# Two-layer conditioned backbone: attention with convolution, gated recurrence, and MLPs

A Trainium2 kernel in Tile, and a series of changes to it. Each change is traced through the code, then its result is given.

The kernel keeps the residual `x` in SBUF and runs an attention-plus-convolution layer, an MLP, a gated recurrent layer and a second MLP over 640 tokens. Projection weights stream in by DMA through `wp`, are split into high and low F32R parts by ScalarE and VectorE, and `product` sums three matmul terms per block into `P2` banks. In the attention phase a loop over five block pairs writes scores into the sixteen `S_all` slots, applies the softmax and turns the probabilities into values that overwrite `qh` and `ql`, while `filler` and `conv_step` interleave modulation and convolution generators. Tiles share slots by tag; a tile takes its slot at its first write, after the last access of the slot's earlier tile. Semaphores generated from the tracked reads and writes order the engines.

## The inputs

The reference program's inputs, by name, type and shape:

~~~text
x_prompt: float32 [1, 128, 1024]
x_sample: float32 [1, 512, 1024]
c: float32 [1, 1024]
cache_k: float32 [1, 1, 128, 2, 64]
cache_v: float32 [1, 1, 128, 2, 64]
state_lru: float32 [1, 1, 2, 1024]
c_ctx: float32 [1024]
w_mod: float32 [2, 1024, 6144]
b_mod: float32 [2, 6144]
norm_mix: float32 [2, 1024]
norm_ffn: float32 [2, 1024]
w_ff1: float32 [2, 1024, 4096]
w_ff2: float32 [2, 4096, 1024]
att_in: float32 [1, 1024, 1792]
att_out: float32 [1, 1024, 1024]
att_sink: float32 [1, 8]
conv_w: float32 [1, 31, 512]
conv_b: float32 [1, 512]
conv_norm_g: float32 [1, 512]
conv_norm_b: float32 [1, 512]
lru_in: float32 [1, 1024, 2048]
lru_out: float32 [1, 1024, 1024]
lru_conv_w: float32 [1, 4, 1024]
lru_conv_b: float32 [1, 1024]
lru_wa: float32 [1, 2, 8, 128, 128]
lru_ba: float32 [1, 2, 1024]
lru_wx: float32 [1, 2, 8, 128, 128]
lru_bx: float32 [1, 2, 1024]
lru_lam: float32 [1, 2, 1024]
final_norm: float32 [1024]
~~~

## The kernel

This version passes the check below.

~~~python
from contextlib import ExitStack
from itertools import count
import numpy as np
import concourse.bass as bass
import concourse.tile as tile
from concourse import mybir
from concourse._compat import with_exitstack
F32 = mybir.dt.float32
F32R = mybir.dt.float32r
AF = mybir.ActivationFunctionType
ALU = mybir.AluOpType
PSUM = bass.MemoryType.PSUM
VEC = {}
_o = 0
for _n, _w in [("cond", 16), ("norm_mix", 16), ("norm_ffn", 16), ("final_norm", 8), ("b_mod", 96),
               ("conv_w", 124), ("conv_b", 4), ("cn_g", 4), ("cn_b", 4), ("lconv_w", 32), ("lconv_b", 8),
               ("ba", 16), ("bx", 16), ("lam", 16), ("state", 16), ("sink", 8)]:
    VEC[_n] = (_o, _o + _w)
    _o += _w
NVEC = _o
KSLOT = {0: (0, 3), 1: (0, 4), 2: (1, 5), 3: (2, 5)}
MSLOT = {0: (3, 6), 1: (1, 5), 2: (1, 5), 3: (0, 3)}
SLOT = [0, 1, 3, 4]
SWAP16 = [(i + 16) % 32 for i in range(32)]
XW = 644
def hy(v):
    return v.rearrange("p (h t) -> p h t", h=2)
@with_exitstack
def backbone(ctx, tc, vecs, xT, wmod, w_att, w_ao, w_ff1, w_ff2, w_li, w_lo, w_lg, kcT, vc,
             ident_d, mask_d, rope_d, yo, nkT, nvT, nst):
    nc = tc.nc
    const = ctx.enter_context(tc.tile_pool(name="const", bufs=1))
    wp = ctx.enter_context(tc.tile_pool(name="wp", bufs=1))
    hp = ctx.enter_context(tc.tile_pool(name="hp", bufs=1))
    banks = {}
    def psum(n2, n1):
        if banks:
            banks["st"].close()
        st = banks["st"] = ctx.enter_context(ExitStack())
        for k, n in ((2, n2), (1, n1)):
            if n:
                banks[k] = st.enter_context(tc.tile_pool(name=f"ps{k}", bufs=n, space=PSUM, reuse_waits="tile"))
    def P2():
        return banks[2].tile([128, 2, 512], F32, name="p2", tag="p2")
    def P1():
        return banks[1].tile([128, 512], F32, name="p1", tag="p1")
    psum(2, 4)
    def f32(ap):
        return ap.bitcast(F32)
    def sub_lo(out, full, hi):
        nc.vector.tensor_tensor(out, full, f32(hi), op=ALU.subtract)
    vt = const.tile([128, NVEC], F32, name="vt")
    nc.sync.dma_start(vt, vecs)
    def V(name):
        a, b = VEC[name]
        return vt[:, a:b]
    ident = const.tile([128, 128], F32, name="ident")
    ones = const.tile([128, 128], F32, name="ones")
    nc.vector.memset(ones, 1.0)
    x = const.tile([128, 8, 2, 320], F32, name="x")
    R = const.tile([128, 2, 320], F32, name="R")
    def weights(ap, offset=4000):
        with tc.high_priority(offset=offset):
            raw = wp.tile([128, 1024], F32, name="wraw", tag="wraw", bufs=3)
            nc.sync.dma_start(raw, ap)
            hi = wp.tile([128, 1024], F32R, name="whi", tag="whi", bufs=3)
            nc.scalar.activation(hi, raw, AF.Copy)
            lo = wp.tile([128, 1024], F32R, name="wlo", tag="wlo", bufs=3)
            sub_lo(lo, raw, hi)
        return hi, lo
    def product(p, wh, wl, cols, rhs, wa=320, wb=320):
        n = len(cols)
        for i, (c, (rh, rl)) in enumerate(zip(cols, rhs)):
            s, e = i == 0, i == n - 1
            cs = slice(c * 128, c * 128 + 128)
            a, b = p[:, 0, 0:wa], p[:, 1, 0:wb]
            mm = nc.tensor.matmul
            mm(a, wh[:, cs], rh[:, 0, 0:wa], start=s, stop=False)
            mm(a, wh[:, cs], rl[:, 0, 0:wa], start=False, stop=False)
            mm(b, wh[:, cs], rh[:, 1, 0:wb], start=s, stop=False)
            mm(b, wh[:, cs], rl[:, 1, 0:wb], start=False, stop=False)
            mm(a, wl[:, cs], rh[:, 0, 0:wa], start=False, stop=e)
            mm(b, wl[:, cs], rh[:, 1, 0:wb], start=False, stop=e)
    def add_gated(n, p, gate):
        for s, (a, b) in enumerate(((0, 256), (256, 320))):
            v = x[:, n, :, a:b]
            nc.vector.scalar_tensor_tensor(v, p[:, :, a:b], gate[:, n, s:s + 1], v, op0=ALU.mult, op1=ALU.add)
    def newton(v, r, t):
        nc.scalar.activation(t, v, AF.Sqrt)
        nc.vector.reciprocal(r, t)
        nc.scalar.activation(t, r, AF.Square)
        nc.vector.scalar_tensor_tensor(t, t, -0.5, v, op0=ALU.mult, op1=ALU.mult)
        nc.vector.scalar_tensor_tensor(r, t, 1.5, r, op0=ALU.add, op1=ALU.mult)
    SEG = ((0, 256), (256, 320))
    NM = 3
    TUNE = 6, 3, 5, 3, 9
    class Norm:
        def __init__(self, pool, S=None, shift=None):
            self.pool, self.n, self.S, self.later = pool, 0, S, []
            self.hh = hp.tile([128, 8, 2, 322], F32R if S is not None else F32, name="hh", tag="hh")
            if S is not None:
                self.hl = hp.tile([128, 8, 2, 322], F32R, name="hl", tag="hl")
            if shift is not None:
                self.shift(shift)
        def shift(self, v):
            nc.vector.tensor_copy(self.hh[:, :, 0, 320:322], v)
            sub_lo(self.hl[:, :, 0, 320:322], v, self.hh[:, :, 0, 320:322])
        def add(self, kt):
            self.scaled(kt)
            self.square(kt)
        def scaled(self, kt):
            S, hh = self.S, self.hh
            if S is None:
                f = hh[:, kt].rearrange("p h t -> p (h t)")
                for o, (a, b) in zip((hy(f[:, 0:512]), hy(f[:, 512:640])), SEG):
                    nc.scalar.activation(o, x[:, kt, :, a:b], AF.Copy, scale=V("final_norm")[:, kt:kt + 1])
            else:
                xs = self.pool.tile([128, 2, 320], F32, name="xs", tag="t", bufs=4)
                for s, (a, b) in enumerate(SEG):
                    nc.scalar.activation(hh[:, kt, :, a:b], x[:, kt, :, a:b], AF.Copy, scale=S[:, kt, s:s + 1])
                    nc.vector.tensor_scalar(xs[:, :, a:b], x[:, kt, :, a:b], S[:, kt, s:s + 1], None, op0=ALU.mult)
                sub_lo(self.hl[:, kt, :, 0:320], xs, hh[:, kt, :, 0:320])
        def square(self, kt):
            sq = self.pool.tile([128, 640], F32, name="sq", tag="t", bufs=4)
            nc.scalar.activation(sq, x[:, kt].rearrange("p h t -> p (h t)"), AF.Square)
            self.n += 1
            if self.n == 1:
                self.acc = sq
            elif self.n < 8:
                nc.vector.tensor_tensor(self.acc, self.acc, sq, op=ALU.add)
            else:
                self.last = sq
        def rstd(self):
            st = P1()
            for b in range(5):
                for i, t in enumerate((self.acc, self.last)):
                    o = (b // 2) * 320 + (b % 2) * 128
                    for rows, c in ([(slice(0, 128), t[:, o:o + 128])] if b < 4 else
                                    [(slice(0, 64), t[:, 256:320]), (slice(64, 128), t[:, 576:640])]):
                        nc.tensor.matmul(st[rows, b:b + 1], c, ones[:, 0:1], start=(i == 0), stop=(i == 1))
            v, r, t = (const.tile([128, 5], F32, name=n) for n in ("nv", "nr", "nt"))
            nc.vector.tensor_scalar(v, st[:, 0:5], 1.0 / 1024, 1e-6, op0=ALU.mult, op1=ALU.add)
            newton(v, r, t)
            return r
        def finish(self, pool):
            if self.later is None:
                return
            nc.vector.tensor_tensor(self.acc, self.acc, self.last, op=ALU.add)
            p = P2()
            for h in range(2):
                nc.tensor.matmul(p[:, h, 0:320], ones, self.acc[:, h * 320:h * 320 + 320], start=True, stop=True)
            v, t = (pool.tile([128, 2, 320], F32, name=n, tag="t", bufs=4) for n in ("nv", "nt"))
            nc.vector.tensor_scalar(v, p[:, :, 0:320], 1.0 / 1024, 1e-6, op0=ALU.mult, op1=ALU.add)
            newton(v, R, t)
            for f in self.later:
                f()
            self.later = None
        def then(self, f):
            if self.later is None:
                f()
            else:
                self.later.append(f)
        def rhs(self):
            return [(self.hh[:, k], self.hl[:, k]) for k in range(8)]
    def normed(out, p):
        for o, (a, b) in out:
            nc.vector.tensor_tensor(o, p[:, :, a:b], R[:, :, a:b], op=ALU.mult)
        bs = const.tile([128, 2], F32, name="bs", tag="bs", bufs=8)
        nc.vector.tensor_copy(bs, p[:, 0, 320:322])
        return bs
    def pairs(hh, hl, ks):
        return [(hh[:, k], hl[:, k]) for k in ks]
    mods = ExitStack()
    mp = mods.enter_context(tc.tile_pool(name="mp", bufs=1))
    base = mp.tile([128, 8, 32], F32, name="base")
    nc.gpsimd.memset(base, 0.0)
    sg = const.tile([128, 8, 2], F32, name="sg")
    cv = V("cond").rearrange("p (k s) -> p k s", s=2)
    nc.scalar.activation(sg, cv, AF.Sigmoid)
    nc.vector.tensor_tensor(base[:, :, 0:2], sg, cv, op=ALU.mult)
    MOD, SC = {}, {}
    def mod_tile(l, g):
        MOD[l, g] = const.tile([128, 16, 2], F32, name=f"mod{l}{g}")
        return P1()
    def mod_mm(p, raw, half, kt):
        for q in range(4):
            nc.tensor.matmul(p[32 * q:32 * q + 32, half * 256:half * 256 + 256], base[:, kt],
                             raw[:, q * 256:q * 256 + 256], start=(kt == 0), stop=(kt == 7))
    def mod_finish(l, g, half, p, pool):
        t = pool.tile([128, 256], F32, name="mt", tag="mt", bufs=1)
        nc.vector.transpose(out=t, in_=p[:, half * 256:half * 256 + 256])
        tv = t.rearrange("p (c j) -> p c j", j=32)
        m = MOD[l, g][:, half * 8:half * 8 + 8]
        o = (l * 3 + g) * 16 + half * 8
        nc.vector.tensor_tensor(m, tv[:, :, 0:2], V("b_mod")[:, o:o + 8, None].to_broadcast([128, 8, 2]), op=ALU.add)
        if (g, half) in ((0, 1), (2, 0)):
            nm = V("norm_mix" if g == 0 else "norm_ffn")[:, l * 8:l * 8 + 8, None].to_broadcast([128, 8, 2])
            s = const.tile([128, 8, 2], F32, name=f"sc{l}{g}")
            nc.vector.scalar_tensor_tensor(s, m, 1.0, nm, op0=ALU.add, op1=ALU.mult)
            SC[l, g] = s
    def mod_gen(l, g, pool):
        p = mod_tile(l, g)
        for half in (1, 0):
            for kt in range(8):
                raw = pool.tile([128, 1024], F32, name="mraw", tag="mraw", bufs=NM)
                nc.sync.dma_start(raw, wmod[l, g, half, kt])
                mod_mm(p, raw, half, kt)
                if kt == 7:
                    mod_finish(l, g, half, p, pool)
                yield
    fill = []
    def filler(n):
        while n and fill:
            try:
                next(fill[0])
                n -= 1
            except StopIteration:
                fill.pop(0)
    att = ExitStack()
    ap_ = att.enter_context(tc.tile_pool(name="ap", bufs=1, reuse_waits="tile"))
    inner = att.enter_context(ExitStack())
    bp = inner.enter_context(tc.tile_pool(name="bp", bufs=1, reuse_waits="tile"))
    p0 = mod_tile(0, 0)
    def first_mods(half):
        for kt in range(8):
            raw = (bp.tile([128, 1024], F32, name="mraw", tag="m", bufs=3) if kt % 2 else
                   wp.tile([128, 1024], F32, name="wraw", tag="wraw", bufs=3))
            nc.sync.dma_start(raw, wmod[0, 0, half, kt])
            mod_mm(p0, raw, half, kt)
        mod_finish(0, 0, half, p0, mp)
    first_mods(1)
    early = []
    for k in range(0, 8, 2):
        nc.sync.dma_start(x[:, k:k + 2].rearrange("p k h t -> p k (h t)"), xT[:, k:k + 2])
        if k == 6:
            early.append(weights(w_att[0], 0))
    nm = Norm(ap_, SC[0, 0])
    for k in range(8):
        nm.scaled(k)
    first_mods(0)
    for i in range(1, 3):
        early.append(weights(w_att[i], 0))
    nc.sync.dma_start(ident, ident_d)
    for k in range(8):
        nm.square(k)
    nm.shift(MOD[0, 0][:, 0:8])
    mask = bp.tile([128, 768], F32, name="mask")
    rope = bp.tile([128, 2, 512], F32, name="rope")
    kc = ap_.tile([128, 128], F32, name="kc", tag="t", bufs=4)
    vcs = ap_.tile([128, 128], F32, name="vcs", tag="t", bufs=4)
    nc.sync.dma_start(mask, mask_d)
    nc.sync.dma_start(rope, rope_d)
    nc.sync.dma_start(kc, kcT)
    nc.sync.dma_start(vcs, vc)
    qh = ap_.tile([128, 4, 640], F32R, name="qh")
    ql = ap_.tile([128, 4, 640], F32R, name="ql")
    kh = bp.tile([128, 2, 768], F32R, name="kh")
    kl = bp.tile([128, 2, 768], F32R, name="kl")
    vv = bp.tile([128, 6, 128], F32, name="vv")
    for v in (kh, kl):
        for kv in range(2):
            nc.gpsimd.memset(f32(v[64 - kv * 64:128 - kv * 64, kv]), 0.0)
    def keys(o, src):
        w = src.shape[1]
        for kv in range(2):
            r = slice(kv * 64, kv * 64 + 64)
            nc.scalar.activation(kh[r, kv, o:o + w], src[r], AF.Copy)
            sub_lo(kl[r, kv, o:o + w], src[r], kh[r, kv, o:o + w])
    keys(256, kc)
    nc.scalar.activation(vv[:, 2], vcs, AF.Copy)
    def att_unit(i, rhs):
        wh, wl = early[i] if i < len(early) else weights(w_att[i])
        p = P2()
        product(p, wh, wl, range(8), rhs, wa=322 if i else 320)
        if i == 0:
            o = p[:, 0, 320:322]
            for c, (rh, rl) in enumerate(rhs):
                cs = slice(c * 128, c * 128 + 128)
                sh, sl = rh[:, 0, 320:322], rl[:, 0, 320:322]
                nc.tensor.matmul(o, wh[:, cs], sh, start=(c == 0), stop=False)
                nc.tensor.matmul(o, wh[:, cs], sl, start=False, stop=False)
                nc.tensor.matmul(o, wl[:, cs], sh, start=False, stop=(c == 7))
        nm.finish(ap_)
        return p
    rhs = nm.rhs()
    U, Z = [], []
    def lat(t, o=0):
        return t[:, o:o + 512].rearrange("p (h t) -> p h t", h=2)
    def cxt(t, o):
        return t[:, o:o + 128].rearrange("p (h t) -> p h t", h=2)
    def conv_gen(j):
        z = Z[j]
        u = U[j]
        wv = V("conv_w")[:, j * 31:j * 31 + 31]
        nc.vector.tensor_scalar(z, u[:, 0:655], wv[:, 0:1], V("conv_b")[:, j:j + 1], op0=ALU.mult, op1=ALU.add)
        yield
        for k in range(1, 31):
            nc.vector.scalar_tensor_tensor(z, u[:, k:k + 655], wv[:, k:k + 1], z, op0=ALU.mult, op1=ALU.add)
            yield
    cwh = const.tile([128, 31], F32R, name="cwh")
    cwl = const.tile([128, 31], F32, name="cwl")
    nc.vector.tensor_copy(cwh, V("conv_w")[:, 93:124])
    sub_lo(cwl, V("conv_w")[:, 93:124], cwh)
    def conv_mm():
        uh, ul = U[3]
        pz = P2()
        pz = [pz[:, 0], pz[:, 1]]
        for k in range(31):
            dg = bp.tile([128, 2, 128], F32R, name="dg", tag="dg", bufs=2)
            for i, w in enumerate((f32(cwh), cwl)):
                nc.scalar.activation(dg[:, i], ident, AF.Copy, scale=w[:, k:k + 1])
            for i, (d, u) in enumerate(((0, uh), (0, ul), (1, uh))):
                for p, o in zip(pz, (0, 327)):
                    nc.tensor.matmul(p[:, 0:328], dg[:, d], u[:, o + k:o + k + 328],
                                     start=(k + i == 0), stop=(k == 30 and i == 2))
            if k == 30:
                for p, a, b, o in zip(pz, (0, 328), (328, 655), (0, 1)):
                    nc.scalar.activation(Z[3][:, a:b], p[:, o:o + b - a], AF.Identity, bias=V("conv_b")[:, 3:4])
            yield
    convs = []
    def conv_step(n):
        while n and convs:
            try:
                next(convs[0])
                n -= 1
            except StopIteration:
                convs.pop(0)
    def conv_in(j):
        pa = att_unit(2 * j, rhs)
        pg = att_unit(2 * j + 1, rhs)
        ta = ap_.tile([128, 2, 320], F32, name="ta", tag="t", bufs=4)
        ba = normed([(ta, (0, 320))], pa)
        sgm = ap_.tile([128, 2, 320], F32, name="sgm", tag="t", bufs=4)
        bg = normed([(sgm, (0, 320))], pg)
        for q, (a, b) in enumerate(SEG):
            nc.scalar.activation(sgm[:, :, a:b], sgm[:, :, a:b], AF.Sigmoid, bias=bg[:, q:q + 1])
        v = [(ta[:, :, a:b], ba[:, q:q + 1], sgm[:, :, a:b]) for q, (a, b) in enumerate(SEG)]
        us = [ap_.tile([128, 685], F32R if j == 3 else F32, name="u", tag="u", bufs=5) for _ in range(1 + j // 3)]
        for u in us:
            for a, b in ((0, 15), (527, 542), (670, 685)):
                nc.gpsimd.memset(f32(u[:, a:b]) if j == 3 else u[:, a:b], 0.0)
        for i, (x0, b0, g0) in enumerate(v):
            if j < 3:
                o = lat(us[0], 15) if i == 0 else cxt(us[0], 542)
                nc.vector.scalar_tensor_tensor(o, x0, b0, g0, op0=ALU.add, op1=ALU.mult)
            else:
                nc.vector.scalar_tensor_tensor(x0, x0, b0, g0, op0=ALU.add, op1=ALU.mult)
                oh, ol = (lat(u, 15) if i == 0 else cxt(u, 542) for u in us)
                nc.scalar.activation(oh, x0, AF.Copy)
                sub_lo(ol, x0, oh)
        Z.append(ap_.tile([128, 655], F32, name=f"z{j}"))
        if j < 3:
            U.append(us[0])
            convs.append(conv_gen(j))
        else:
            U.append(us)
    def unpack(p):
        t = ap_.tile([128, 640], F32, name="qkv", tag="t", bufs=4)
        bs = normed([(lat(t), SEG[0]), (cxt(t, 512), SEG[1])], p)
        for q, (a, b) in enumerate(((0, 512), (512, 640))):
            nc.scalar.activation(t[:, a:b], t[:, a:b], AF.Identity, bias=bs[:, q:q + 1])
        return t
    def rotate(t):
        t1 = bp.tile([128, 512], F32, name="rt1", tag="m", bufs=3)
        nc.vector.stream_shuffle(t1, t[:, 0:512], SWAP16)
        nc.vector.tensor_tensor(t1, t1, rope[:, 1], op=ALU.mult)
        nc.vector.tensor_tensor(t[:, 0:512], t[:, 0:512], rope[:, 0], op=ALU.mult)
        nc.vector.tensor_tensor(t[:, 0:512], t[:, 0:512], t1, op=ALU.add)
    def key():
        t = unpack(att_unit(8, rhs))
        nc.sync.dma_start(nkT, t[:, 512:640])
        keys(640, t[:, 512:640])
        rotate(t)
        keys(0, t[:, 0:256])
        keys(384, t[:, 256:512])
    def value():
        t = unpack(att_unit(9, rhs))
        nc.sync.dma_start(nvT, t[:, 512:640])
        return t
    def turn(t):
        p = P2()
        for b in range(5):
            nc.tensor.transpose(p[:, b // 4, (b % 4) * 128:(b % 4) * 128 + 128], t[:, b * 128:b * 128 + 128], ident)
        pv = p.rearrange("p k (s d) -> p k s d", d=128)
        for k, i, s0, s1 in ((0, 0, 0, 2), (0, 2, 3, 5), (1, 0, 5, 6)):
            nc.scalar.activation(vv[:, s0:s1], pv[:, k, i:i + s1 - s0], AF.Copy)
    def query(c):
        t = unpack(att_unit(10 + c, rhs))
        rotate(t)
        nc.scalar.activation(qh[:, c], t, AF.Copy)
        sub_lo(ql[:, c], t, qh[:, c])
    conv_in(0)
    conv_in(1)
    key()
    v = value()
    query(0)
    query(1)
    turn(v)
    query(2)
    query(3)
    conv_in(2)
    conv_in(3)
    fill.append(mod_gen(0, 1, mp))
    sink = V("sink")
    S_all = [hp.tile([128, 8, 512], F32, name="S", tag=t) for t in ("hl", "hh")]
    slot = count()
    class Block:
        def __init__(self, n, kv):
            self.n, self.kv = n, kv
            if n < 4:
                (k0, k1), (m0, m1) = KSLOT[n], MSLOT[n]
                self.K = kh[:, kv, k0 * 128:k1 * 128], kl[:, kv, k0 * 128:k1 * 128]
                self.vs = list(range(k0, k1))
            else:
                m0, m1 = 0, 1
                self.K = kh[:, kv, 640:768], kl[:, kv, 640:768]
                self.vs = [5]
            self.N = 128 * (m1 - m0)
            self.mask = mask[:, m0 * 128:m1 * 128]
            self.qs = slice(n * 128, n * 128 + 128)
        def scores(self):
            qs, N, kv = self.qs, self.N, self.kv
            KH, KL = self.K
            self.mx = bp.tile([128, 4], F32, name="mx", tag="mx", bufs=2)
            self.ss = bp.tile([128, 4], F32, name="ss", tag="ss", bufs=2)
            self.es = bp.tile([128, 4], F32, name="es", tag="es", bufs=2)
            self.S = []
            for g in range(4):
                p = P1()
                o = p[:, 0:N]
                nc.tensor.matmul(o, qh[:, g, qs], KH, start=True, stop=False)
                nc.tensor.matmul(o, qh[:, g, qs], KL, start=False, stop=False)
                nc.tensor.matmul(o, ql[:, g, qs], KH, start=False, stop=True)
                i = next(slot) % 16
                s = S_all[i // 8][:, i % 8]
                nc.vector.tensor_tensor_reduce(out=s[:, :N], in0=o, in1=self.mask, scale=0.125,
                                               scalar=sink[:, kv * 4 + g:kv * 4 + g + 1],
                                               op0=ALU.add, op1=ALU.max, accum_out=self.mx[:, g:g + 1])
                self.S.append(s)
        def softmax(self):
            N, kv, mx, ss, es, S = self.N, self.kv, self.mx, self.ss, self.es, self.S
            nc.vector.tensor_scalar(mx, mx, -1.0, None, op0=ALU.mult)
            nc.vector.tensor_tensor(es, sink[:, kv * 4:kv * 4 + 4], mx, op=ALU.add)
            for g in range(4):
                nc.scalar.activation(S[g][:, :N], S[g][:, :N], AF.Exp, bias=mx[:, g:g + 1], scale=1.0,
                                     accum_out=ss[:, g:g + 1])
            nc.scalar.activation(es, es, AF.Exp)
            nc.vector.tensor_tensor(ss, ss, es, op=ALU.add)
            nc.vector.reciprocal(ss, ss)
            for g in range(4):
                nc.scalar.activation(S[g][:, :N], S[g][:, :N], AF.Copy, scale=ss[:, g:g + 1])
    def emit_values(n):
        pair = blocks[n]
        pav = P1()
        vs = pair[0].vs
        for j, sl in enumerate(vs):
            th = bp.tile([128, 2, 512], F32, name="th", tag="m", bufs=3)
            pt = P2()
            for b in pair:
                for g in range(4):
                    nc.tensor.transpose(pt[:, b.kv, g * 128:g * 128 + 128], b.S[g][:, j * 128:j * 128 + 128], ident)
            nc.scalar.activation(th, pt, AF.Copy)
            for b in pair:
                c = slice(b.kv * 64, b.kv * 64 + 64)
                nc.tensor.matmul(pav[c], vv[:, sl, c], th[:, b.kv], start=(j == 0), stop=(j == len(vs) - 1))
        pv4 = pav.rearrange("p (g t) -> p g t", g=4)
        qs = pair[0].qs
        nc.scalar.activation(qh[:, :, qs], pv4, AF.Copy)
        sub_lo(ql[:, :, qs], pv4, qh[:, :, qs])
    cm = []
    def layer_norm():
        zs = ((0, 512), (527, 655))
        zb = lambda b: 527 if b == 4 else b * 128
        def total(t):
            acc = ap_.tile([128, 685], F32, name="zsum", tag="u", bufs=5)
            nc.vector.tensor_tensor(acc[:, 0:655], t[0], t[1], op=ALU.add)
            for v in t[2:]:
                nc.vector.tensor_tensor(acc[:, 0:655], acc[:, 0:655], v, op=ALU.add)
            return acc
        acc = total(Z)
        yield
        pm = [P1(), P1()]
        for p, (a, b) in zip(pm, zs):
            nc.tensor.matmul(p[:, 0:b - a], ones, acc[:, a:b], start=True, stop=True)
        SQ = []
        for j in range(4):
            for p, (a, b) in zip(pm, zs):
                nc.vector.scalar_tensor_tensor(Z[j][:, a:b], p[:, 0:b - a], -1.0 / 512, Z[j][:, a:b],
                                               op0=ALU.mult, op1=ALU.add)
            sq = ap_.tile([128, 685], F32, name="zsq", tag="u", bufs=5)
            nc.scalar.activation(sq[:, 0:655], Z[j], AF.Square)
            SQ.append(sq)
            if j:
                nc.vector.tensor_tensor(SQ[0][:, 0:655], SQ[0][:, 0:655], sq[:, 0:655], op=ALU.add)
        yield
        pv = [P1(), P1()]
        v = ap_.tile([128, 640], F32, name="lv", tag="t", bufs=4)
        r = ap_.tile([128, 640], F32, name="lr", tag="t", bufs=4)
        t = ap_.tile([128, 640], F32, name="lt", tag="t", bufs=4)
        for p, (a, b), o in zip(pv, zs, (0, 512)):
            nc.tensor.matmul(p[:, 0:b - a], ones, SQ[0][:, a:b], start=True, stop=True)
            nc.vector.tensor_scalar(v[:, o:o + b - a], p[:, 0:b - a], 1.0 / 512, 1e-6, op0=ALU.mult, op1=ALU.add)
        newton(v, r, t)
        yield
        mhl = hp.tile([128, 2, 4, 2, 320], F32R, name="mhl", tag="hh")
        mh, ml = mhl[:, 0], mhl[:, 1]
        cm.extend(pairs(mh, ml, range(4)))
        for j in range(4):
            s32 = ap_.tile([128, 2, 320], F32, name="s32", tag="t", bufs=4)
            for o, (a, b), (c0, c1) in zip((0, 512), zs, SEG):
                zv = Z[j][:, a:b]
                nc.vector.tensor_tensor(zv, zv, r[:, o:o + b - a], op=ALU.mult)
                nc.scalar.activation(s32[:, :, c0:c1], hy(zv), AF.Silu,
                                     bias=V("cn_b")[:, j:j + 1], scale=V("cn_g")[:, j:j + 1])
            nc.scalar.activation(mh[:, j], s32, AF.Copy)
            sub_lo(ml[:, j], s32, mh[:, j])
    blocks = [[Block(n, kv) for kv in range(2)] for n in (4, 0, 1, 2, 3)]
    def out_proj(w, i, rhs, add):
        wh, wl = weights(w[i])
        for h in range(2):
            p = P2()
            product(p, wh, wl, [2 * k + h for k in range(4)], rhs)
            add(2 * (i % 4) + h, p)
    def add_plain(n, p):
        for h, a, b, xh, xa in ((0, 0, 256, 0, 0), (0, 256, 320, 1, 0), (1, 0, 192, 1, 64)):
            v = x[:, n, xh, xa:xa + b - a]
            nc.vector.scalar_tensor_tensor(v, p[:, h, a:b], G[:, n, 0:1], v, op0=ALU.mult, op1=ALU.add)
        v = x[:, n, :, 256:320]
        nc.vector.scalar_tensor_tensor(v, hy(p[:, 1, 192:320]), G[:, n, 1:2], v, op0=ALU.mult, op1=ALU.add)
    qr = [(hy(qh[:, g]), hy(ql[:, g])) for g in range(4)]
    ln = layer_norm()
    fill.append(conv_mm())
    fill.append(mod_gen(0, 2, mp))
    F1, F2, F3, CS, L0 = TUNE
    filler(F1)
    for i, pair in enumerate(blocks):
        for b in pair:
            b.scores()
            filler(F2)
        for b in pair:
            b.softmax()
        if i == CS:
            conv_step(200)
        if i:
            emit_values(i - 1)
        filler(F3)
        if i >= L0:
            next(ln, None)
    conv_step(200)
    emit_values(4)
    filler(100)
    for _ in ln:
        pass
    psum(3, 2)
    G = MOD[0, 1][:, 0:8]
    for t in range(4):
        out_proj(w_ao, t, qr, add_plain)
    nm = Norm(ap_, SC[0, 2], MOD[0, 1][:, 8:16])
    def add_norm(n, p):
        add_gated(n, p, G)
        nm.add(n)
    for t in range(4):
        out_proj(w_ao, 4 + t, cm, add_norm)
    att.close()
    def mlp(l, pre, gate, pool, nfill, nxt):
        rhs = pre.rhs()
        def square(p):
            r = pool.tile([128, 2, 320], F32, name="fr", tag="t", bufs=4)
            bs = normed([(r, (0, 320))], p)
            for q, (a, b) in enumerate(SEG):
                nc.scalar.activation(r[:, :, a:b], r[:, :, a:b], AF.Relu, bias=bs[:, q:q + 1])
            fh = pool.tile([128, 2, 320], F32R, name="fh", tag="fh", bufs=10)
            nc.scalar.activation(fh, r, AF.Square)
            nc.vector.tensor_tensor(r, r, r, op=ALU.mult)
            fl = pool.tile([128, 2, 320], F32R, name="fl", tag="fl", bufs=10)
            sub_lo(fl, r, fh)
            hid.append((fh, fl))
        for G4 in range(4):
            hid = []
            for f in range(8):
                wh, wl = weights(w_ff1[l, G4 * 8 + f])
                p = P2()
                product(p, wh, wl, range(8), rhs, wa=322)
                pre.finish(pool)
                pre.then(lambda p=p: square(p))
                filler(nfill)
            if G4 == 3:
                nrm = nxt()
            for n in range(8):
                wh, wl = weights(w_ff2[l, G4 * 8 + n])
                p = P2()
                product(p, wh, wl, range(8), hid)
                add_gated(n, p, gate)
                if G4 == 3:
                    nrm.add(n)
                filler(nfill)
        return nrm
    with ExitStack() as ff:
        pool = ff.enter_context(tc.tile_pool(name="ff0", bufs=1, reuse_waits="tile"))
        for g in range(3):
            fill.append(mod_gen(1, g, pool))
        nm = mlp(0, nm, MOD[0, 2][:, 8:16], pool, 1,
                 lambda: Norm(pool, SC[1, 0], MOD[1, 0][:, 0:8]))
    mods.close()
    lru = ExitStack()
    lp = lru.enter_context(tc.tile_pool(name="lp", bufs=1, reuse_waits="tile"))
    sp = const.tile([128, 16], F32, name="sp")
    sp4 = const.tile([128, 16], F32, name="sp4")
    z2 = const.tile([128, 16], F32, name="z2")
    pl = const.tile([128, 16], F32, name="pl")
    lam = V("lam")
    nc.vector.tensor_scalar(pl, lam, -1.0, None, op0=ALU.mult)
    nc.vector.tensor_tensor(sp, pl, lam, op=ALU.min)
    nc.scalar.activation(sp, sp, AF.Sigmoid)
    nc.vector.tensor_scalar(z2, sp, -1.0, 2.0, op0=ALU.mult, op1=ALU.add)
    nc.vector.reciprocal(z2, z2)
    nc.vector.tensor_tensor(sp, sp, z2, op=ALU.mult)
    nc.vector.tensor_tensor(z2, sp, sp, op=ALU.mult)
    poly = const.tile([128, 16], F32, name="poly")
    nc.vector.tensor_scalar(poly, z2, 1.0 / 19, 1.0 / 17, op0=ALU.mult, op1=ALU.add)
    for k in range(7, -1, -1):
        nc.vector.tensor_tensor(poly, poly, z2, op=ALU.mult)
        nc.vector.tensor_scalar(poly, poly, 1.0 / (2 * k + 1), None, op0=ALU.add)
    nc.vector.scalar_tensor_tensor(sp, poly, 2.0, sp, op0=ALU.mult, op1=ALU.mult)
    nc.vector.scalar_tensor_tensor(sp, pl, 0.0, sp, op0=ALU.max, op1=ALU.add)
    nc.vector.tensor_scalar(sp4, sp, 4.0, None, op0=ALU.mult)
    nc.vector.tensor_scalar(sp, sp, -4.0, None, op0=ALU.mult)
    hb = const.tile([128, 32], F32, name="hb")
    nc.vector.tensor_scalar(hb[:, 0:16], V("ba"), 0.5, None, op0=ALU.mult)
    nc.vector.tensor_scalar(hb[:, 16:32], V("bx"), 0.5, None, op0=ALU.mult)
    nst_t = const.tile([128, 16], F32, name="nst_t")
    rhs = nm.rhs()
    T = {}
    def lt(name, bufs, w=XW, dt=F32):
        return lp.tile([128, w], dt, name=name, tag=name, bufs=bufs)
    def rec(j):
        wh, wl = weights(w_li[(j // 4) * 8 + j % 4])
        p = P2()
        product(p, wh, wl, range(8), rhs, wa=322)
        nm.finish(lp)
        nm.then(lambda: conv4(j, p))
    def conv4(j, p):
        t = lp.tile([128, 2, 320], F32, name="rt", tag="t", bufs=4)
        bs = normed([(t, (0, 320))], p)
        rp = lt("rp", 2, 648)
        for a, b in ((0, 1), (513, 515), (643, 648)):
            nc.gpsimd.memset(rp[:, a:b], 0.0)
        for q, (o, (a, b)) in enumerate(zip((lat(rp, 1), cxt(rp, 515)), SEG)):
            nc.scalar.activation(o, t[:, :, a:b], AF.Identity, bias=bs[:, q:q + 1])
        xc = lt("xc", 5)
        wv = V("lconv_w")[:, j * 4:j * 4 + 4]
        nc.vector.tensor_scalar(xc, rp[:, 0:XW], wv[:, 0:1], V("lconv_b")[:, j:j + 1], op0=ALU.mult, op1=ALU.add)
        for k in range(1, 4):
            nc.vector.scalar_tensor_tensor(xc, rp[:, k:k + XW], wv[:, k:k + 1], xc, op0=ALU.mult, op1=ALU.add)
        xh = lt("xh", 2, dt=F32R)
        nc.scalar.activation(xh, xc, AF.Copy)
        xl = lt("xl", 2, dt=F32R)
        sub_lo(xl, xc, xh)
        T[j] = dict(xc=xc, xh=xh, xl=xl)
    GW = {}
    def gates(j):
        if j % 2 == 0:
            GW[0] = weights(w_lg[j // 2])
        wh, wl = GW[0]
        d = T[j]
        pr_ = [(hy(d["xh"]), hy(d["xl"]))]
        for dr in range(2):
            for w, n in enumerate(("ra", "ib")):
                p = P2()
                product(p, wh, wl, [(j % 2) * 4 + dr * 2 + w], pr_, wa=322, wb=322)
                t = lt(n, 4)
                c = w * 16 + dr * 8 + j
                nc.scalar.activation(hy(t), p[:, :, 0:322], AF.Tanh, bias=hb[:, c:c + 1], scale=0.5)
                d[n, dr] = t
    def gate_br(j):
        wh, wl = weights(w_li[(j // 4) * 8 + 4 + j % 4])
        p = P2()
        product(p, wh, wl, range(8), rhs, wa=322)
        g = lt("gt", 4, 640)
        T[j]["gb"] = normed([(hy(g), (0, 320))], p)
        T[j]["g"] = g
    def decay(js):
        for j in js:
            d = T[j]
            for dr in range(2):
                c = slice(dr * 8 + j, dr * 8 + j + 1)
                r, i = d["ra", dr], d["ib", dr]
                t = lt("tt", 4)
                nc.scalar.activation(t, r, AF.Tanh, scale=sp4[:, c], bias=sp4[:, c])
                nc.scalar.activation(r, r, AF.Exp, scale=sp[:, c], bias=sp[:, c])
                a2 = lt("a2", 1)
                nc.scalar.activation(a2, r, AF.Square)
                nc.vector.scalar_tensor_tensor(t, a2, 1.0, t, op0=ALU.add, op1=ALU.mult)
                nc.vector.scalar_tensor_tensor(i, i, 1.0, d["xc"], op0=ALU.add, op1=ALU.mult)
                d["t", dr] = t
    def scans(js):
        for j in js:
            for dr in range(2):
                t = T[j]["t", dr]
                nc.scalar.activation(t, t, AF.Sqrt, scale=0.25)
        for j in js:
            d = T[j]
            for dr in range(2):
                t, i, a = d["t", dr], d["ib", dr], d["ra", dr]
                nc.vector.tensor_tensor(i, t, i, op=ALU.mult)
                h0 = V("state")[:, dr * 8 + j:dr * 8 + j + 1]
                for lo_, hi_, init in ((0, 512, h0), (514, 642, 0.0)):
                    if dr == 0:
                        v = slice(lo_, hi_)
                    else:
                        v = slice(hi_ - 1, lo_ - 1 if lo_ else None, -1)
                    nc.vector.tensor_tensor_scan(t[:, v], a[:, v], i[:, v], init, op0=ALU.mult, op1=ALU.add)
                e = 641 if dr == 0 else 514
                nc.gpsimd.tensor_copy(nst_t[:, dr * 8 + j:dr * 8 + j + 1], t[:, e:e + 1])
            f, b = d["t", 0], d["t", 1]
            hs = lp.tile([128, 2, 320], F32, name="hs", tag="t", bufs=4)
            nc.vector.tensor_tensor(hs[:, :, 0:256], lat(f), lat(b), op=ALU.add)
            nc.vector.tensor_tensor(hs[:, :, 256:320], cxt(f, 514), cxt(b, 514), op=ALU.add)
            d["hs"] = hs
    Y0 = [(lp.tile([128, 2, 320], F32R, name=f"yh{j}"), lp.tile([128, 2, 320], F32R, name=f"yl{j}")) for j in range(4)]
    Y1 = []
    def Yf(j):
        if j < 4:
            return Y0[j]
        Y1.append((lp.tile([128, 2, 320], F32R, name="y1h", tag="ra", bufs=4),
                   lp.tile([128, 2, 320], F32R, name="y1l", tag="ib", bufs=4)))
        return Y1[-1]
    def merge(js):
        for j in js:
            g = hy(T[j]["g"])
            for q, (a, b) in enumerate(SEG):
                nc.scalar.activation(g[:, :, a:b], g[:, :, a:b], AF.Gelu_apprx_tanh, bias=T[j]["gb"][:, q:q + 1])
        for j in js:
            g = hy(T[j]["g"])
            nc.vector.tensor_tensor(g, g, T[j]["hs"], op=ALU.mult)
            yh, yl = Yf(j)
            nc.scalar.activation(yh, g, AF.Copy)
            sub_lo(yl, g, yh)
    G = MOD[1, 1][:, 0:8]
    gated = lambda n, p: add_gated(n, p, G)
    rec(0)
    rec(1)
    rec(2)
    gates(0)
    rec(3)
    gates(1)
    decay([0, 1])
    gate_br(0)
    gates(2)
    scans([0, 1])
    gate_br(1)
    gates(3)
    rec(4)
    merge([0, 1])
    decay([2, 3])
    rec(5)
    scans([2, 3])
    gate_br(2)
    gates(4)
    gate_br(3)
    rec(6)
    gates(5)
    merge([2, 3])
    decay([4, 5])
    rec(7)
    gates(6)
    gate_br(4)
    scans([4, 5])
    gates(7)
    gate_br(5)
    decay([6, 7])
    gate_br(6)
    scans([6, 7])
    gate_br(7)
    merge([4, 5, 6, 7])
    nc.sync.dma_start(nst, nst_t)
    for t in range(4):
        out_proj(w_lo, t, Y0, gated)
    nm = Norm(lp, SC[1, 2], MOD[1, 1][:, 8:16])
    def add_norm(n, p):
        add_gated(n, p, G)
        nm.add(n)
    for t in range(4):
        out_proj(w_lo, 4 + t, Y1, add_norm)
    lru.close()
    with ExitStack() as ff:
        pool = ff.enter_context(tc.tile_pool(name="ff1", bufs=1, reuse_waits="tile"))
        nm = mlp(1, nm, MOD[1, 2][:, 8:16], pool, 0, lambda: Norm(pool))
        r = nm.rstd()
        for b in range(5):
            p = P2()
            for kt in range(8):
                o = p[:, kt // 4, (kt % 4) * 128:(kt % 4) * 128 + 128]
                f = nm.hh[:, kt].rearrange("p h t -> p (h t)")
                nc.tensor.transpose(o, f[:, b * 128:b * 128 + 128], ident)
            o = wp.tile([128, 1024], F32, name="yo", tag="wraw", bufs=3)
            nc.scalar.activation(o[:, 0:512], p[:, 0], AF.Copy, scale=r[:, b:b + 1])
            nc.vector.tensor_scalar(o[:, 512:1024], p[:, 1], r[:, b:b + 1], None, op0=ALU.mult)
            nc.sync.dma_start(yo[b], o)
def _cols(v, n):
    return v.reshape(n, 128).T
def _units(w):
    k, n = w.shape
    return w.reshape(k // 1024, 8, 128, n // 128, 128).transpose(0, 3, 2, 1, 4).reshape(-1, 128, 1024)
def _halves(w):
    return w.reshape(2, 4, 128, 4, 2, 128).transpose(0, 3, 2, 1, 4, 5).reshape(8, 128, 1024)
def _tables():
    m = np.zeros((128, 6, 128), np.float32)
    a = np.arange(128)[:, None]
    b = np.arange(128)[None, :]
    m[:, 1] = np.where(b >= a, 0.0, -8e30)
    m[:, 4] = np.where(b <= a, 0.0, -8e30)
    inv = np.float32(10000.0) ** (-np.arange(16, dtype=np.float32) / np.float32(16))
    t = np.arange(512)
    rope = np.zeros((128, 2, 512), np.float32)
    for p in range(128):
        d = p % 64
        pos = (t // 64 if d < 32 else t % 64).astype(np.float32)
        ang = pos * inv[d % 16]
        rope[p, 0] = np.cos(ang)
        rope[p, 1] = np.sin(ang) if d % 32 >= 16 else -np.sin(ang)
    return np.eye(128, dtype=np.float32), m.reshape(128, 768), rope
def _layout(i):
    D = 1024
    x = np.concatenate([i["x_sample"][0], i["x_prompt"][0]], 0)
    order = np.concatenate([np.arange(256), 512 + np.arange(64), 256 + np.arange(256), 576 + np.arange(64)])
    xT = x[order].T.reshape(8, 128, 640).transpose(1, 0, 2)
    cond = np.stack([i["c"][0], i["c_ctx"]], -1).reshape(8, 128, 2).transpose(1, 0, 2).reshape(128, 16)
    two = lambda v, n: v.reshape(2 * n, 128).T
    parts = dict(
        cond=cond, norm_mix=two(i["norm_mix"], 8), norm_ffn=two(i["norm_ffn"], 8),
        final_norm=_cols(i["final_norm"], 8), b_mod=i["b_mod"].reshape(96, 128).T,
        conv_w=i["conv_w"][0].reshape(31, 4, 128).transpose(2, 1, 0).reshape(128, 124),
        conv_b=_cols(i["conv_b"][0], 4), cn_g=_cols(i["conv_norm_g"][0], 4), cn_b=_cols(i["conv_norm_b"][0], 4),
        lconv_w=i["lru_conv_w"][0].reshape(4, 8, 128).transpose(2, 1, 0).reshape(128, 32),
        lconv_b=_cols(i["lru_conv_b"][0], 8), ba=two(i["lru_ba"][0], 8), bx=two(i["lru_bx"][0], 8),
        lam=two(i["lru_lam"][0], 8), state=two(i["state_lru"][0, 0], 8),
        sink=np.broadcast_to(i["att_sink"][0][None, :], (128, 8)))
    vecs = np.concatenate([parts[n] for n in VEC], 1)
    wmod = i["w_mod"].reshape(2, 8, 128, 3, 2, 8, 4, 32).transpose(0, 3, 4, 1, 2, 6, 5, 7).reshape(2, 3, 2, 8, 128, 1024)
    w = i["att_in"][0]
    cols = []
    for j in range(4):
        cols += [768 + j * 128 + np.arange(128), 1280 + j * 128 + np.arange(128)]
    cols += [512 + np.arange(128), 640 + np.arange(128)]
    heads = []
    for c in range(4):
        heads += [c * 64 + np.arange(64), (c + 4) * 64 + np.arange(64)]
    w_att = _units(w[:, np.concatenate(cols + heads)])
    rows = np.concatenate(heads + [512 + np.arange(512)])
    w_ao = _halves(i["att_out"][0][rows])
    w_ff1 = np.stack([_units(i["w_ff1"][l]) for l in range(2)])
    w_ff2 = np.stack([_units(i["w_ff2"][l]) for l in range(2)])
    ch = [8, 9, 10, 11, 0, 1, 2, 3, 12, 13, 14, 15, 4, 5, 6, 7]
    w_li = _units(i["lru_in"][0])[ch]
    w_lo = _halves(i["lru_out"][0])
    lg = np.stack([i["lru_wa"][0], i["lru_wx"][0]])
    w_lg = lg.reshape(2, 2, 4, 2, 128, 128).transpose(2, 4, 3, 1, 0, 5).reshape(4, 128, 1024)
    kcT = i["cache_k"][0, 0].reshape(128, 128).T
    vc = i["cache_v"][0, 0].reshape(128, 128)
    ident, mask, rope = _tables()
    return dict(vecs=vecs, xT=xT, wmod=wmod, w_att=w_att, w_ao=w_ao, w_ff1=w_ff1, w_ff2=w_ff2, w_li=w_li,
                w_lo=w_lo, w_lg=w_lg, kcT=kcT, vc=vc, ident=ident, mask=mask, rope=rope), order
_OUTS = [("y", (5, 128, 1024)), ("nkT", (128, 128)), ("nvT", (128, 128)), ("nst", (128, 16))]
def kernel(**inputs):
    import concourse.bacc as _bacc
    import concourse.tile as _tile
    from concourse.bass_utils import run_bass_kernel_spmd as _run
    arrs, order = _layout({k: np.asarray(v) for k, v in inputs.items()})
    nc = _bacc.Bacc("TRN2", target_bir_lowering=False, num_devices=1)
    arrays, args = {}, []
    for name, a in arrs.items():
        a = np.ascontiguousarray(a)
        arrays["in_" + name] = a
        args.append(nc.dram_tensor("in_" + name, a.shape, mybir.dt.from_np(a.dtype), kind="ExternalInput").ap())
    for name, shape in _OUTS:
        args.append(nc.dram_tensor("out_" + name, shape, F32, kind="ExternalOutput").ap())
    with _tile.TileContext(nc) as tc:
        backbone(tc, *args)
    r = _run(nc, [arrays], core_ids=[0]).results[0]
    y = np.asarray(r["out_y"]).reshape(640, 1024)
    nk = np.asarray(r["out_nkT"]).T.reshape(1, 1, 128, 2, 64)
    nv = np.asarray(r["out_nvT"]).T.reshape(1, 1, 128, 2, 64)
    st = np.asarray(r["out_nst"]).T.reshape(1, 1, 2, 1024)
    return (np.ascontiguousarray(y[512:])[None], np.ascontiguousarray(y[:512])[None],
            np.ascontiguousarray(nk), np.ascontiguousarray(nv), np.ascontiguousarray(st))
~~~

## The check

Each version is built for the chip and then run in the instruction-level simulator with its race detector on. The run must end, and the outputs must be finite and agree with the reference within bounds. A version can fail by a data race (a PSUM bank conflict among them), a semaphore race, a deadlock, NaN or inf, wrong values, a read of memory that it has not written, or a refusal by the build. The simulator fills memory that was never written with NaN and refuses most reads of bytes that still belong to an earlier tile. Tile gives a tile its slot at its first write; tiles of one tag take their slots in the order in which the code first writes them, while other ready work may be reordered; a deadlock over slots is found when the kernel is built.

## Change 1, to the kernel above

~~~diff
--- before.py
+++ after.py
@@ -44,7 +44,7 @@
         return banks[2].tile([128, 2, 512], F32, name="p2", tag="p2")
     def P1():
         return banks[1].tile([128, 512], F32, name="p1", tag="p1")
-    psum(2, 4)
+    psum(3, 2)
     def f32(ap):
         return ap.bitcast(F32)
     def sub_lo(out, full, hi):
@@ -86,14 +86,13 @@
             v = x[:, n, :, a:b]
             nc.vector.scalar_tensor_tensor(v, p[:, :, a:b], gate[:, n, s:s + 1], v, op0=ALU.mult, op1=ALU.add)
     def newton(v, r, t):
-        nc.scalar.activation(t, v, AF.Sqrt)
-        nc.vector.reciprocal(r, t)
+        nc.scalar.activation(r, v, AF.Abs_reciprocal_sqrt)
         nc.scalar.activation(t, r, AF.Square)
         nc.vector.scalar_tensor_tensor(t, t, -0.5, v, op0=ALU.mult, op1=ALU.mult)
         nc.vector.scalar_tensor_tensor(r, t, 1.5, r, op0=ALU.add, op1=ALU.mult)
     SEG = ((0, 256), (256, 320))
     NM = 3
-    TUNE = 6, 3, 5, 3, 9
+    TUNE = 6, 3, 5, 3, 3
     class Norm:
         def __init__(self, pool, S=None, shift=None):
             self.pool, self.n, self.S, self.later = pool, 0, S, []
@@ -308,7 +307,7 @@
         for k in range(31):
             dg = bp.tile([128, 2, 128], F32R, name="dg", tag="dg", bufs=2)
             for i, w in enumerate((f32(cwh), cwl)):
-                nc.scalar.activation(dg[:, i], ident, AF.Copy, scale=w[:, k:k + 1])
+                nc.gpsimd.tensor_scalar(dg[:, i], ident, w[:, k:k + 1], None, op0=ALU.mult)
             for i, (d, u) in enumerate(((0, uh), (0, ul), (1, uh))):
                 for p, o in zip(pz, (0, 327)):
                     nc.tensor.matmul(p[:, 0:328], dg[:, d], u[:, o + k:o + k + 328],
@@ -348,7 +347,7 @@
                 oh, ol = (lat(u, 15) if i == 0 else cxt(u, 542) for u in us)
                 nc.scalar.activation(oh, x0, AF.Copy)
                 sub_lo(ol, x0, oh)
-        Z.append(ap_.tile([128, 655], F32, name=f"z{j}"))
+        Z.append(ap_.tile([128, 655], F32, name=f"z{j}", tag=f"z{j}"))
         if j < 3:
             U.append(us[0])
             convs.append(conv_gen(j))
@@ -502,9 +501,6 @@
             nc.vector.tensor_scalar(v[:, o:o + b - a], p[:, 0:b - a], 1.0 / 512, 1e-6, op0=ALU.mult, op1=ALU.add)
         newton(v, r, t)
         yield
-        mhl = hp.tile([128, 2, 4, 2, 320], F32R, name="mhl", tag="hh")
-        mh, ml = mhl[:, 0], mhl[:, 1]
-        cm.extend(pairs(mh, ml, range(4)))
         for j in range(4):
             s32 = ap_.tile([128, 2, 320], F32, name="s32", tag="t", bufs=4)
             for o, (a, b), (c0, c1) in zip((0, 512), zs, SEG):
@@ -512,8 +508,11 @@
                 nc.vector.tensor_tensor(zv, zv, r[:, o:o + b - a], op=ALU.mult)
                 nc.scalar.activation(s32[:, :, c0:c1], hy(zv), AF.Silu,
                                      bias=V("cn_b")[:, j:j + 1], scale=V("cn_g")[:, j:j + 1])
-            nc.scalar.activation(mh[:, j], s32, AF.Copy)
-            sub_lo(ml[:, j], s32, mh[:, j])
+            mh = ap_.tile([128, 2, 320], F32R, name="mh", tag="u", bufs=5)
+            ml = ap_.tile([128, 2, 320], F32R, name="ml", tag=f"z{j}")
+            nc.scalar.activation(mh, s32, AF.Copy)
+            sub_lo(ml, s32, mh)
+            cm.append((mh, ml))
     blocks = [[Block(n, kv) for kv in range(2)] for n in (4, 0, 1, 2, 3)]
     def out_proj(w, i, rhs, add):
         wh, wl = weights(w[i])
@@ -537,12 +536,12 @@
         for b in pair:
             b.scores()
             filler(F2)
+        if i:
+            emit_values(i - 1)
         for b in pair:
             b.softmax()
         if i == CS:
             conv_step(200)
-        if i:
-            emit_values(i - 1)
         filler(F3)
         if i >= L0:
             next(ln, None)
~~~

The change re-splits PSUM, uses `AF.Abs_reciprocal_sqrt` in `newton`, builds `dg` on GpSimd, runs `emit_values` before `softmax`, starts `layer_norm` earlier and moves its outputs to tags `u` and `z{j}`. Two things are to be checked: whether two `P1` slots can serve `pm` while `mod_gen` holds one, and whether each `mh` and `ml` takes a slot whose earlier tile has had its last read.

`mod_gen(0, 1)` yields 16 times, `conv_mm` 31, `mod_gen(0, 2)` 16. By the end of `filler(F3)` at `i` three, 6 + 4 × 11 = 50 steps are spent; step 47 wrote `Z[3]`, and `conv_step(200)` ran the other 93, so `total(Z)` reads complete tiles. At `i` four, step 61 leaves `mod_gen(0, 2)` holding one `P1`. The first `pm` tile takes the other and the second waits. The last two `mod_gen` steps open no `P1` tile and read nothing of `pm`, so they run ahead; `mod_finish` ends that tile and its slot serves `pm`. `pv` follows `filler(100)`.

Tag `u` has five slots, filled by `acc` and four `zsq` tiles. The `pm` matmuls end `acc`, the additions end three `zsq`, and the `pv` matmuls end `SQ[0]`, all before four `mh` are written. Tag `z{j}` has one slot: the `AF.Silu` lines read `Z[j]` last, and `ml` is written from their `s32`.

`emit_values(i - 1)` reads the eight `S_all` slots that pair `i` does not write. `dg` has only SBUF operands, and the Newton step refines the new estimate.

Verdict: it passes the check.

Result: the version passed the check.

## Change 2, to the kernel above

~~~diff
--- before.py
+++ after.py
@@ -93,7 +93,7 @@
         nc.vector.scalar_tensor_tensor(r, t, 1.5, r, op0=ALU.add, op1=ALU.mult)
     SEG = ((0, 256), (256, 320))
     NM = 3
-    TUNE = 6, 3, 5, 3, 9
+    TUNE = 6, 3, 5, 3, 3
     class Norm:
         def __init__(self, pool, S=None, shift=None):
             self.pool, self.n, self.S, self.later = pool, 0, S, []
@@ -541,8 +541,6 @@
             b.softmax()
         if i == CS:
             conv_step(200)
-        if i:
-            emit_values(i - 1)
         filler(F3)
         if i >= L0:
             next(ln, None)
~~~

The change lowers the last `TUNE` value from nine to three, so `layer_norm` advances inside the block loop, and removes the loop's call to `emit_values(i - 1)`. Two things are to be checked: whether all four `Z` tiles are complete in program order when `total(Z)` reads them, and whether every block's probabilities in `S_all` are turned into values in `qh` and `ql` before their slots are reused.

`mod_gen(0, 1)` has 16 steps and `conv_mm` 31, so `Z[3]` is written at filler step 47. `filler(F1)` gives 6 steps and each iteration 3 + 3 + 5 = 11, which makes 50 by the end of `filler(F3)` at `i` three. In the same iteration `conv_step(200)` runs the 3 × 31 = 93 steps of the other three tiles. `next(ln, None)` comes after both, so `total(Z)` reads four complete tiles.

Each pair fills eight slots through `next(slot) % 16`, so pair `i` writes over pair `i - 2`. Values reach `qh` and `ql` only through `pav` in `emit_values`. The one call left is `emit_values(4)`, for `n` three, columns 384 to 511. Pairs 0 to 3 are normalised by `softmax` but never multiplied by `vv`, and the slots of pairs 0 to 2 are written again by pairs 2 to 4.

The other 512 of 640 columns still hold the queries that `query(c)` wrote. `qr` hands them to `out_proj`, and `add_plain` adds the projection to `x`. Every read is ordered and of written memory, so the kernel ends with wrong values.

Verdict: it gives wrong values.

Result: the version gave wrong values.

~~~text
output 0 (1, 128, 1024): relative error 6.302e-01 (under 2e-2 is asked for); farthest at (0, 53, 344): -0.5746015906333923 for 6.325857162475586
output 1 (1, 512, 1024): relative error 5.082e-01 (under 2e-2 is asked for); farthest at (0, 54, 480): 5.309569835662842 for -1.9401824474334717
output 2 (1, 1, 128, 2, 64): relative error 7.104e-07 (under 2e-2 is asked for); farthest at (0, 0, 0, 0, 44): 4.598991870880127 for 4.598985195159912
output 3 (1, 1, 128, 2, 64): relative error 7.156e-07 (under 2e-2 is asked for); farthest at (0, 0, 108, 0, 59): -1.6957476139068604 for -1.6957542896270752
output 4 (1, 1, 2, 1024): relative error 4.004e-01 (under 2e-2 is asked for); farthest at (0, 0, 0, 172): 6.227459907531738 for -2.2093276977539062
~~~

## Change 3, to the kernel above

~~~diff
--- before.py
+++ after.py
@@ -467,7 +467,8 @@
         qs = pair[0].qs
         nc.scalar.activation(qh[:, :, qs], pv4, AF.Copy)
         sub_lo(ql[:, :, qs], pv4, qh[:, :, qs])
-    cm = []
+    mhl = hp.tile([128, 2, 4, 2, 320], F32R, name="mhl", tag="hh")
+    mh, ml = mhl[:, 0], mhl[:, 1]
     def layer_norm():
         zs = ((0, 512), (527, 655))
         zb = lambda b: 527 if b == 4 else b * 128
@@ -502,9 +503,6 @@
             nc.vector.tensor_scalar(v[:, o:o + b - a], p[:, 0:b - a], 1.0 / 512, 1e-6, op0=ALU.mult, op1=ALU.add)
         newton(v, r, t)
         yield
-        mhl = hp.tile([128, 2, 4, 2, 320], F32R, name="mhl", tag="hh")
-        mh, ml = mhl[:, 0], mhl[:, 1]
-        cm.extend(pairs(mh, ml, range(4)))
         for j in range(4):
             s32 = ap_.tile([128, 2, 320], F32, name="s32", tag="t", bufs=4)
             for o, (a, b), (c0, c1) in zip((0, 512), zs, SEG):
@@ -528,6 +526,7 @@
         v = x[:, n, :, 256:320]
         nc.vector.scalar_tensor_tensor(v, hy(p[:, 1, 192:320]), G[:, n, 1:2], v, op0=ALU.mult, op1=ALU.add)
     qr = [(hy(qh[:, g]), hy(ql[:, g])) for g in range(4)]
+    cm = pairs(mh, ml, range(4))
     ln = layer_norm()
     fill.append(conv_mm())
     fill.append(mod_gen(0, 2, mp))
~~~

The change moves the `mhl` tile call and its `mh` and `ml` views ahead of `layer_norm`, and builds `cm` once before the generator is created. Two things are to be checked: whether `mhl` takes the `hh` slot only after the last read of the `S_all` tile there, and whether the views in `cm` are fully written by `layer_norm` before `out_proj` reads them.

A tile takes its slot at its first write, and the first write of `mhl` is still `nc.scalar.activation(mh[:, j], s32, AF.Copy)`, in the last part of `layer_norm`. With the last `TUNE` value at nine the loop never advances `ln`, so that line follows `emit_values(4)`. Five pairs use slots 0 to 39 modulo 16; pairs 1 and 3 lie in `S_all[1]`, tag `hh`, and pair 4 in `S_all[0]`. The last read of `S_all[1]` is therefore `emit_values(3)`, at `i` four, ahead of the first write of `mhl`. The earlier `tile` call reserves nothing.

`cm` holds four pairs of views, `mh[:, k]` and `ml[:, k]`, of one tile; building them reads no data. `layer_norm` sees the same `mh` and `ml` from the enclosing function, and no later line rebinds them. `SEG` covers columns 0 to 319 of `s32`, so all four `j` are written whole. `for _ in ln` exhausts the generator before `out_proj(w_ao, 4 + t, cm, add_norm)` reads them.

The next `Norm` first writes its `hh` in `shift`, ahead of those reads in the code, so that write waits for them to release the slot; the products need nothing from that `hh`, so no circle forms.

Verdict: it passes the check.

Result: the version passed the check.

## Change 4, to the kernel above

~~~diff
--- before.py
+++ after.py
@@ -308,7 +308,7 @@
         for k in range(31):
             dg = bp.tile([128, 2, 128], F32R, name="dg", tag="dg", bufs=2)
             for i, w in enumerate((f32(cwh), cwl)):
-                nc.scalar.activation(dg[:, i], ident, AF.Copy, scale=w[:, k:k + 1])
+                nc.gpsimd.tensor_scalar(dg[:, i], ident, w[:, k:k + 1], None, op0=ALU.mult)
             for i, (d, u) in enumerate(((0, uh), (0, ul), (1, uh))):
                 for p, o in zip(pz, (0, 327)):
                     nc.tensor.matmul(p[:, 0:328], dg[:, d], u[:, o + k:o + k + 328],
@@ -537,12 +537,12 @@
         for b in pair:
             b.scores()
             filler(F2)
+        if i:
+            emit_values(i - 1)
         for b in pair:
             b.softmax()
         if i == CS:
             conv_step(200)
-        if i:
-            emit_values(i - 1)
         filler(F3)
         if i >= L0:
             next(ln, None)
~~~

The change builds the `dg` diagonals with `nc.gpsimd.tensor_scalar` instead of a ScalarE copy, and calls `emit_values(i - 1)` before the current pair's `softmax`. Two things are to be checked: whether GpSimd may form `dg` from its operands with the same F32R values, and whether `emit_values(i - 1)` reads normalised probabilities from `S_all` slots that the current pair's `scores` have not overwritten.

`ident`, the columns of `f32(cwh)` and `cwl`, and `dg` are all SBUF tiles; the Trainium skill's page GPSIMD Engine Reference bars that engine from PSUM. The scalar is one value per partition, and each Q7 core handles its own 16 partitions, so no core needs another's output. Entries of `ident` are 1 or 0, so every product is the weight itself or zero, and the output tile is F32R as before the edit. Tag `dg` keeps two slots: a diagonal for step `k` waits for the matmuls of step `k - 2`, and the matmuls of step `k` wait for both GpSimd writes.

Pair `i` takes eight consecutive counts of `next(slot) % 16`, so even pairs fill `S_all[0]` and odd pairs `S_all[1]`. At iteration `i` the `scores` calls write one half, and `emit_values(i - 1)` reads the other, which `softmax` normalised in iteration `i - 1`. The half that `scores` overwrites belongs to pair `i - 2`, read one iteration earlier.

`emit_values(i - 1)` overwrites only its own 128 columns of `qh` and `ql`; pair `i` and later pairs read other columns. `emit_values(4)` still follows the last `softmax`.

Verdict: it passes the check.

Result: the version passed the check.

## Change 5, on top of change 1

~~~diff
--- before.py
+++ after.py
@@ -86,7 +86,8 @@
             v = x[:, n, :, a:b]
             nc.vector.scalar_tensor_tensor(v, p[:, :, a:b], gate[:, n, s:s + 1], v, op0=ALU.mult, op1=ALU.add)
     def newton(v, r, t):
-        nc.scalar.activation(r, v, AF.Abs_reciprocal_sqrt)
+        nc.scalar.activation(t, v, AF.Sqrt)
+        nc.vector.reciprocal(r, t)
         nc.scalar.activation(t, r, AF.Square)
         nc.vector.scalar_tensor_tensor(t, t, -0.5, v, op0=ALU.mult, op1=ALU.mult)
         nc.vector.scalar_tensor_tensor(r, t, 1.5, r, op0=ALU.add, op1=ALU.mult)
~~~

The change makes `newton` compute its starting estimate with `AF.Sqrt` into `t` and a VectorE reciprocal into `r`, in place of one `AF.Abs_reciprocal_sqrt` activation. Two things are to be checked: whether `t` is consumed by the reciprocal before `AF.Square` overwrites it, and whether the tag `t` slots in `layer_norm` and `finish` still suffice when `t` is first written before `r`.

`nc.scalar.activation(t, v, AF.Sqrt)` writes `t`; `nc.vector.reciprocal(r, t)` reads it and writes `r`. `nc.scalar.activation(t, r, AF.Square)` reads that `r`, so it waits for the reciprocal to complete, and by then the reciprocal's read of `t` is over. The same dependency covers the overwrite. Every `v` carries `1e-6` added to a mean square, so the root is not zero, and the two closing lines are a Newton step for the inverse root.

In `layer_norm` tag `t` has four slots, and `v`, `t`, `r` are now first written in that order instead of `v`, `r`, `t`. The three fit together, none waits for another's release, and the fourth slot serves the first `s32`. The step with `-0.5` ends `v` and the last line ends `t`, which frees slots for the following `s32` tiles.

In `finish`, `r` is `R` from `const`, so only `v` and `t` draw on the tag. The addition ends `self.last` and the two matmuls end `self.acc` before `v` can be written. `kc` and `vcs` are released by `keys(256, kc)` and the `vv` copy, which need nothing from `finish`.

Verdict: it passes the check.

Result: the version passed the check.
